# A change to a kernel

A Trainium2 kernel in Tile. Each change is traced through the code before it is run; then its result is given, and at the end why.

## The inputs

From the reference program:

~~~python
D_MODEL = 1024
BATCH = 1
SEQ = 256
DEPTH = 2
GRID_W = 64
CTX_LEN = 256
N_MIXERS = 2
CHUNK = 128
D_FF = 2816
FFN_RES = 0.5
NORM_EPS = 1e-6
N_MOD = 9
M_HEADS = 8
M_DK = D_MODEL // 16
M_DV = D_MODEL // M_HEADS
M_QK = M_HEADS * M_DK
M_V = M_HEADS * M_DV
CONV_W = 5
M_IN = 2 * M_QK + 2 * M_V + 4 * M_HEADS
M_INIT = -1e30
R_HEADS = 4
R_DK = D_MODEL // R_HEADS
R_DV = 2 * R_DK
R_QK = R_HEADS * R_DK
R_V = R_HEADS * R_DV
R_IN = 2 * R_QK + 2 * R_V
ROPE_BASE = 10000.0
N_A = (DEPTH + 1) // 2
N_B = DEPTH // 2
kernel_name = "hybrid_mlstm_retention_macaron_dit"
F32 = jnp.float32
_drawn_inputs = setup_inputs
def setup_inputs(seed: int = 0) -> dict:
    key = jax.random.key(seed)
    ks = jax.random.split(key, 20)
    nrm = lambda k, shape, s: jax.random.normal(k, shape, F32) * s
    x = nrm(ks[0], (BATCH, SEQ, D_MODEL), 1.0)
    c = nrm(ks[1], (BATCH, D_MODEL), 1.0)
    ctx = nrm(ks[2], (BATCH, CTX_LEN, D_MODEL), 1.0)
    c_ctx = nrm(ks[3], (D_MODEL,), 1.0)
    mod_w = nrm(ks[4], (DEPTH, D_MODEL, N_MOD * D_MODEL), 0.5 * D_MODEL ** -0.5)
    mod_b = nrm(ks[5], (DEPTH, N_MOD * D_MODEL), 0.01)
    norm_g = 1.0 + nrm(ks[6], (DEPTH, 3, D_MODEL), 0.01)
    ffn_w13 = nrm(ks[7], (DEPTH, 2, D_MODEL, 2 * D_FF), D_MODEL ** -0.5)
    ffn_w2 = nrm(ks[8], (DEPTH, 2, D_FF, D_MODEL), D_FF ** -0.5)
    m_w_in = nrm(ks[9], (N_A, D_MODEL, M_IN), D_MODEL ** -0.5)
    f_bias = jnp.linspace(3.0, 6.0, M_HEADS, dtype=F32)
    zero_h = jnp.zeros((M_HEADS,), F32)
    m_gate_b = jnp.concatenate([zero_h, f_bias, zero_h, f_bias]) + nrm(ks[10], (N_A, 4 * M_HEADS), 0.1)
    m_conv_w = nrm(ks[11], (N_A, CONV_W, 2 * M_QK), CONV_W ** -0.5)
    m_norm_g = 1.0 + nrm(ks[12], (N_A, M_V), 0.01)
    m_w_out = nrm(ks[13], (N_A, M_V, D_MODEL), M_V ** -0.5)
    r_w_in = nrm(ks[14], (N_B, D_MODEL, R_IN), D_MODEL ** -0.5)
    decay0 = jnp.log(jnp.exp2(5.0 + jnp.arange(R_HEADS, dtype=F32)) - 1.0)
    r_decay = decay0 + nrm(ks[15], (N_B, 2, R_HEADS), 0.05)
    r_norm_g = 1.0 + nrm(ks[16], (N_B, R_V), 0.01)
    r_w_out = nrm(ks[17], (N_B, R_V, D_MODEL), R_V ** -0.5)
    final_g = 1.0 + nrm(ks[18], (D_MODEL,), 0.01)
    return {"x": x, "c": c, "ctx": ctx, "c_ctx": c_ctx, "mod_w": mod_w, "mod_b": mod_b,
            "norm_g": norm_g, "ffn_w13": ffn_w13, "ffn_w2": ffn_w2, "m_w_in": m_w_in,
            "m_gate_b": m_gate_b, "m_conv_w": m_conv_w, "m_norm_g": m_norm_g, "m_w_out": m_w_out,
            "r_w_in": r_w_in, "r_decay": r_decay, "r_norm_g": r_norm_g, "r_w_out": r_w_out,
            "final_g": final_g}
def setup_inputs(seed=0):
    import zlib
    import numpy as np
    out = dict(_drawn_inputs(seed))
    spreads = {}
    factors = {'mod_b': 3.616, 'norm_g': 8.0, 'm_norm_g': 8.0, 'r_norm_g': 8.0, 'final_g': 5.807}
    for name, (base, spread) in spreads.items():
        noise = np.random.default_rng([zlib.crc32(name.encode()), seed]).standard_normal(out[name].shape)
        drawn = base * np.exp(spread * noise) if base else spread * noise
        out[name] = __import__('jax').numpy.asarray(drawn.astype(out[name].dtype))
    for name, factor in factors.items():
        out[name] = (out[name] * factor).astype(out[name].dtype)
    return out
~~~

## The kernel

This version passes the check below. Parts that the changes do not touch are left out, as marked.

~~~python
from contextlib import ExitStack
import numpy as np
import concourse.bacc as bacc
import concourse.bass as bass
import concourse.tile as tile
from concourse import mybir
from concourse.bass_utils import run_bass_kernel_spmd
F32 = mybir.dt.float32
F32R = mybir.dt.float32r
AF = mybir.ActivationFunctionType
ALU = mybir.AluOpType
AX = mybir.AxisListType
PSUM = bass.MemoryType.PSUM
DM = 1024
KT = 8
DFF = 2816
NT = 512
EPS = 1e-6
NEG = -1e30
def shape_consts():
    i = np.arange(128)
    s, t = i[:, None], i[None, :]
# ... lines 23 to 36 left out
    row, col = (tok // 64).astype(np.float32), (tok % 64).astype(np.float32)
# ... lines 38 to 40 left out
def kernel(**inputs):
    A = {k: np.asarray(v) for k, v in inputs.items()}
# ... lines 43 to 66 left out
    dr = {k: nc.dram_tensor(k, v.shape, F32, kind="ExternalInput").ap() for k, v in arrays.items()}
    out = nc.dram_tensor("out", (256, 1024), F32, kind="ExternalOutput").ap()
# ... lines 69 to 72 left out
def build(nc, tc, dr, out):
    V, S, G, TE = nc.vector, nc.scalar, nc.gpsimd, nc.tensor
    es = ExitStack()
    def pool(name, bufs=1, st=es, **k):
        return st.enter_context(tc.tile_pool(name=name, bufs=bufs, **k))
# ... lines 78 to 86 left out
    def bankA():
        return psA.tile([128, 512], F32, name="A", tag="A")
    def bankY():
        return psY.tile([128, 512], F32, name="Y", tag="Y")
    def t2k(dtype=F32, n=512):
        return tmp.tile([128, 520], dtype, name="t", tag="t")[:, :n]
    def in_order():
        return tc.manual_schedule(engines={mybir.EngineType.PE})
    def seg(s):
        return slice(s * 256, s * 256 + 256)
    V.memset(fill.tile([128, 24], F32, name="fill"), 0.0)
    ident = const.tile([128, 128], F32, name="ident")
    nc.gpsimd.dma_start(out=ident, in_=dr["c1"][:, 0:128])
    cst = const.tile([128, 258], F32, name="cst")
    nc.gpsimd.dma_start(out=cst, in_=dr["c1"][:, 128:386])
    up, low = cst[:, 0:128], cst[:, 128:256]
    ones = const.tile([128, 128], F32, name="ones")
    V.memset(ones, 1.0)
    mhalf = const.tile([128, 16], F32, name="mhalf")
    V.memset(mhalf, -0.5)
    VT = const.tile([128, 256], F32, name="VT")
    XT = const.tile([128, KT, NT], F32, name="XT")
    xh = const.tile([128, KT, NT], F32R, name="xh")
    xl = const.tile([128, KT, NT], F32R, name="xl")
    MD = [const.tile([128, 2, 72], F32, name=f"MD{l}") for l in range(2)]
    GP = [const.tile([128, 2, 3, 8], F32, name=f"GP{l}") for l in range(2)]
    GT = [const.tile([128, 2, 3, 8], F32, name=f"GT{l}") for l in range(2)]
    SC = const.tile([128, 32], F32, name="SC")[:, :16]
    NG = VT[:, 16:64]
    FG = VT[:, 64:72]
    CW = VT[:, 72:112]
    MB = VT[:, 112:256]
    def split2(src, hi, lo):
        S.activation(out=hi, in_=src, func=AF.Copy)
        return V.tensor_tensor(out=lo, in0=src, in1=hi.bitcast(F32), op=ALU.subtract)
    def mm3(ps, l, r, first, last):
        TE.matmul(ps, l[0], r[0], start=first, stop=False)
        TE.matmul(ps, l[0], r[1], start=False, stop=False)
        return TE.matmul(ps, l[1], r[0], start=False, stop=last)
    def rstd_of(ms, n, scale):
        a = small.tile([128, 16], F32, name="rsa")[:, :n]
        V.tensor_scalar(out=a, in0=ms, scalar1=scale, scalar2=EPS, op0=ALU.mult, op1=ALU.add)
        b = small.tile([128, 16], F32, name="rsb")[:, :n]
        G.tensor_tensor(out=b, in0=a, in1=mhalf[:, :n], op=ALU.pow)
        return b
    def norm_tile(N, s, k):
        src = XT[:, k, seg(s)]
        keep = k in (0, 6, 7)
        sq = nrm.tile([128, 256], F32, name="nacc" if keep else "nsq", bufs=4 if keep else 2)
        S.activation(out=sq, in_=src, func=AF.Square)
        if keep:
            N.setdefault(s, []).append(sq)
        else:
            G.tensor_tensor(out=N[s][0], in0=N[s][0], in1=sq, op=ALU.add)
    def norm_rstd(N, s, ps):
        for t in range(2):
            for i, a in enumerate(N[s]):
                TE.matmul(ps[:, 256 + t:257 + t], a[:, t * 128:(t + 1) * 128], ones[:, 0:1],
                          start=(i == 0), stop=(i == len(N[s]) - 1))
        return rstd_of(ps[:, 256:258], 2, 1.0 / DM)
    def norm_bcast(r, ps):
        for t in range(2):
            TE.matmul(ps[:, t * 128:(t + 1) * 128], r[:, t:t + 1].to_broadcast([128, 128]), ident,
                      start=True, stop=True)
        return ps[:, 0:256]
# ... lines 152 to 165 left out
    def norm_seg(N, s, l, j):
        ps = bankA() if s == 0 else bankY()
        norm_apply(s, l, j, norm_bcast(norm_rstd(N, s, ps), ps))
    def accum(k, ps, gate, s):
        V.scalar_tensor_tensor(out=XT[:, k, seg(s)], in0=ps, scalar=gate[:, s, k:k + 1], in1=XT[:, k, seg(s)],
                               op0=ALU.mult, op1=ALU.add)
    def mods_finish(l, ns, ws):
        for n in ns[::2]:
            j, e = n // 6, n // 2 % 3
            for w in ws:
                m = MD[l][:, w, n * 4:n * 4 + 8]
                if e == 1:
                    V.scalar_tensor_tensor(out=GP[l][:, w, j], in0=m, scalar=1.0,
                                           in1=NG[:, (l * 3 + j) * 8:(l * 3 + j) * 8 + 8], op0=ALU.add, op1=ALU.mult)
                if e == 2:
                    V.tensor_scalar(out=GT[l][:, w, j], in0=m, scalar1=(1.0 if j == 1 else 0.5), scalar2=None,
                                    op0=ALU.mult)
    def mod_pieces(groups, mp):
        pieces = [(l, g, f) for l, g in groups for f in range(g[0] * 4, g[-1] * 4 + 4)]
        raw = {}
        def need(l, f):
            return (1,) if l == 1 and f >= 40 else (0, 1)
        def load(i):
            l, g, f = pieces[i]
            raw[i] = mp["r"].tile([128, DM], F32, name="mr", tag="mr")
            nc.sync.dma_start(out=raw[i], in_=dr["mod_t"][l, f * 128:(f + 1) * 128, :])
        def add(i):
            l, g, f = pieces[i]
            for q in range(i, min(i + 3, len(pieces))):
                if q not in raw:
                    load(q)
            for w in need(l, f):
                V.tensor_tensor_reduce(out=mp["j"], in0=raw[i], in1=mp["c"][:, w], scale=1.0,
                                       scalar=MB[:, l * 72 + f:l * 72 + f + 1], op0=ALU.mult, op1=ALU.add,
                                       accum_out=MD[l][:, w, f:f + 1])
            if f == g[-1] * 4 + 3:
                for n in g[::2]:
                    mods_finish(l, (n,), need(l, n * 4))
        def piece(i):
            def fn(W):
                with tc.issue_after(state["lo"].ins):
                    add(i)
            return (fn, None, None)
        return [piece(i) for i in range(len(pieces))]
    def spread(res, extra, marks):
        mixed, done = [], 0
        for i, r in enumerate(res):
            mixed.append(r)
            want = 0
            for (i0, n0), (i1, n1) in zip(marks, marks[1:]):
                if i + 1 > i0:
                    want = n0 + (n1 - n0) * (min(i + 1, i1) - i0) // (i1 - i0)
            mixed.extend(extra[done:want])
            done = max(done, want)
        return mixed
    def ffn(l, which, segs, groups, on_tile, on_seg, first="seg"):
# ... lines 222 to 226 left out
        P = {}
# ... lines 228 to 231 left out
        def start(W):
            if groups:
# ... lines 234 to 236 left out
                else:
                    mp["c"] = mc = pool("mc", 1, st).tile([128, 2, DM], F32, name="mc")
                    mp["j"] = pool("mj", 1, st).tile([128, DM], mybir.dt.bfloat16, name="mj")
# ... lines 240 to 242 left out
            if shift:
                G.memset(pool("gf", 1, st).tile([128, shift], F32, name="gf"), 0.0)
# ... lines 245 to 249 left out
        for d0, nd in parts:
            for p in range(d0, d0 + nd, 2):
                sv = {}
                for ab in range(2):
# ... lines 254 to 272 left out
                    def done(p=p, ab=ab, sv=sv):
                        ps = sv["ps", ab]
                        for m in range(2):
                            if ab == 0:
                                sv[m] = P["s"].tile([128, 512], F32, name="s", tag="s")
                                S.activation(out=sv[m][:, a:z], in_=ps[m][:, a:z], func=AF.Silu)
                            else:
                                g = P["s"].tile([128, 512], F32, name="s", tag="s")
                                V.tensor_tensor(out=g[:, a:z], in0=sv[m][:, a:z], in1=ps[m][:, a:z], op=ALU.mult)
                                gh = P["g"].tile([128, 512], F32R, name="gh", tag="gh")
                                gl = P["g"].tile([128, 512], F32R, name="gl", tag="gl")
                                split2(g[:, a:z], gh[:, a:z], gl[:, a:z])
                                gs[p + m] = (gh, gl)
                    def fn(W, half=half, done=done, by_seg=p == 0 and first == "seg" and len(segs) > 1):
                        half(W, 0)
                        if not by_seg:
                            half(W, 1)
                        done()
                    if first == "k" and p == 0:
                        def fn0(W, ab=ab, sv=sv):
                            sv["ps", ab] = U["ps", ab] = {m: bankA() for m in range(2)}
                            first_products[ab](W)
# ... lines 295 to 302 left out
            for mg in range(2):
                Y = {}
# ... lines 305 to 311 left out
                    def products(W, Y, b, e, k0, nk, first, stop, done, Wm=None):
                        for h0 in range(0, nk, 2):
                            for m in range(4):
                                for k in range(h0, h0 + 2):
                                    i = mm3(Y[m][:, b:e], [W(i, k)[:, m * 128:(m + 1) * 128] for i in range(2)],
                                            [x[:, b:e] for x in gs[k0 + k]], first and k == 0, stop and k == nk - 1)
                                if stop and h0 + 2 == nk:
                                    done(m)
                            if h0 == 0 and Wm:
                                Wm.mid()
                        return i
                    def fn(W, k0=k0, nk=nk, mg=mg, Y=Y, f=f, last=last, fin=fin, stop=stop):
                        if f:
                            Y.update({m: bankY() for m in range(4)})
                        def done(m):
                            for s in segs:
                                accum(mg * 4 + m, Y[m][:, seg(s)], GT[l][:, :, j], s)
                                if fin and last:
                                    on_tile(s, mg * 4 + m)
                        products(W, Y, a, z, k0, nk, f, stop, done, W)
                        if last and fin and mg == 1:
                            on_seg(segs[0])
                    def fn0(W, k0=k0, nk=nk, Y=Y):
                        Y.update({m: bankA() for m in range(4)})
                        Y["W"] = W, k0, nk
                        products(W, Y, 0, 256, k0, nk, True, False, None, W)
                    def fn1(W, k0=k0, nk=nk, Y=Y):
                        W0, k00, nk0 = Y["W"]
                        def done(s):
                            def fn(m):
                                accum(4 + m, Y[m][:, seg(s)], GT[l][:, :, j], s)
                                on_tile(s, 4 + m)
                            return fn
# ... lines 345 to 368 left out
        S.activation(out=z, in_=src, func=AF.Abs)
        S.activation(out=z, in_=z, func=AF.Exp, scale=-1.0)
        V.tensor_scalar(out=w, in0=z, scalar1=2.0, scalar2=None, op0=ALU.add)
        V.reciprocal(out=w, in_=w)
        V.tensor_tensor(out=w, in0=w, in1=z, op=ALU.mult)
        V.tensor_tensor(out=q, in0=w, in1=w, op=ALU.mult)
        V.tensor_scalar(out=z, in0=q, scalar1=1.0 / 15, scalar2=1.0 / 13, op0=ALU.mult, op1=ALU.add)
# ... lines 376 to 378 left out
        V.tensor_tensor(out=z, in0=z, in1=w, op=ALU.mult)
        V.tensor_scalar(out=m, in0=src, scalar1=0.0, scalar2=None, op0=ALU.min)
        V.scalar_tensor_tensor(out=dst, in0=z, scalar=-2.0, in1=m, op0=ALU.mult, op1=ALU.add)
    def token_major(W, Y, tt, kh):
        for h0 in (0, 2):
            for t in tt:
                for k in (h0, h0 + 1):
                    kk = kh * 4 + k
                    mm3(Y[t], [z[:, kk, t * 128:(t + 1) * 128] for z in (xh, xl)], (W(0, k), W(1, k)),
                        kk == 0, kk == 7)
            if h0 == 0:
                W.mid()
    def mlstm(on_tile, on_seg):
# ... lines 392 to 394 left out
        X = {}
        def start(W):
# ... lines 397 to 401 left out
            X["gb"] = p.tile([32, 1], F32, name="gb")
            nc.gpsimd.dma_start(out=X["gb"], in_=dr["m_gb"])
            X["q"] = p.tile([128, 4, NT], F32, name="q")
            X["k"] = p.tile([128, 4, NT], F32, name="k")
# ... lines 406 to 408 left out
            wgh = X["p2"].tile([128, KT, 128], F32R, name="b4", tag="b4")
            wgl = X["p2"].tile([128, KT, 128], F32R, name="b4", tag="b4")
# ... lines 411 to 415 left out
        def qk(u):
            src = win[:, u * 256:(u + 1) * 256].rearrange("(k p) c -> p k c", p=128)
            def fn(W):
                pp = {m: bankA() for m in range(2)}
                for b, e in ([(0, 256), (256, 512)] if u == 0 else [(0, 512)]):
                    for hf in range(2):
# ... lines 422 to 428 left out
                for m in range(2):
# ... lines 430 to 432 left out
                    G.memset(pad[:, :, 258:260], 0.0)
                    S.activation(out=pad[:, :, 2:258], in_=pp[m].rearrange("p (s t) -> p s t", s=2), func=AF.Copy)
                    cv = t2k()
                    cs = cv.rearrange("p (s t) -> p s t", s=2)
                    V.tensor_scalar(out=cs, in0=pad[:, :, 0:256], scalar1=CW[:, c:c + 1], scalar2=None, op0=ALU.mult)
                    for w in range(1, 5):
                        V.scalar_tensor_tensor(out=cs, in0=pad[:, :, w:w + 256], scalar=CW[:, w * 8 + c:w * 8 + c + 1],
                                               in1=cs, op0=ALU.mult, op1=ALU.add)
                    S.activation(out=X["q" if c < 4 else "k"][:, c % 4, :], in_=cv, func=AF.Silu)
            return (fn, src, "k")
        def vo(u):
            Y = {}
            r = []
            for kh in range(2):
                src = win[kh * 512:(kh + 1) * 512, 1024 + u * 512:1024 + (u + 1) * 512].rearrange(
                    "(k p) c -> p k c", p=128)
                def fn(W, kh=kh):
                    if kh == 0:
                        for t in range(4):
                            Y[t] = bankY()
                        if u < 2:
                            X["v"][u] = X["p"].tile([128, 4, 4, 129], F32, name=f"v{u}")
                            G.memset(X["v"][u][:, :, :, 128:129], 1.0)
                        else:
                            X["so"][u - 2] = X["p"].tile([128, 4, 512], F32, name=f"so{u}")
                            ng = X["p"].tile([128, 512], F32, name="ng", tag="ng")
# ... lines 459 to 463 left out
                    for t in range(4):
                        if kh == 1:
                            if u < 2:
                                S.activation(out=X["v"][u][:, t, :, 0:128],
                                             in_=Y[t].rearrange("p (h e) -> p h e", h=4), func=AF.Copy)
                            else:
                                so = X["so"][u - 2][:, t, :]
                                S.activation(out=so, in_=Y[t], func=AF.Tanh, scale=0.5)
                                V.scalar_tensor_tensor(out=so, in0=so, scalar=1.0, in1=X["ng"],
                                                       op0=ALU.add, op1=ALU.mult)
                r.append((fn, src, "k"))
            return r
        def wout(hh, u):
            src = dr["m_out"][hh * 512:(hh + 1) * 512, u * 512:(u + 1) * 512].rearrange("(k p) c -> p k c", p=128)
            def products(W, Y, u, b, e, done, Wm=None):
                for h0 in (0, 2):
                    for m in range(4):
                        for k in (h0, h0 + 1):
                            kk = hh * 4 + k
                            i = mm3(Y[m][:, b:e], [W(i, k)[:, m * 128:(m + 1) * 128] for i in range(2)],
                                    (xh[:, kk, b:e], xl[:, kk, b:e]), k == 0, k == 3)
                        if h0:
                            done(u, m, Y[m])
                    if h0 == 0 and Wm:
                        Wm.mid()
                return i
            def done(ss):
                def fn(u, m, y):
                    for s in ss:
                        accum(u * 4 + m, y[:, seg(s)], GT[0][:, :, 1], s)
                        if hh == 1:
                            on_tile(s, u * 4 + m)
                return fn
            def fn(W):
                products(W, {m: bankY() for m in range(4)}, u, 0, 512, done((0, 1)), W)
            def fn0(W):
                X["W"] = W
                products(W, {m: bankA() for m in range(4)}, 0, 0, 256, done((0,)), W)
            def fn1(W):
                W0 = X["W"]
                i = products(W, {m: bankA() for m in range(4)}, 1, 0, 256, done((0,)))
                on_seg(0)
                with tc.issue_after(i.ins):
                    products(W0, {m: bankY() for m in range(4)}, 0, 256, 512, done((1,)))
                    W.mid()
                    products(W, {m: bankY() for m in range(4)}, 1, 256, 512, done((1,)))
                on_seg(1)
            return ((fn, src, "k") if hh == 0 else (fn0, src, "k") if u == 0 else (fn1, src, "k2"))
        def part(f, *a):
            return (lambda W: f(X, *a), None, None)
        res += [qk(0), part(gates), qk(2)] + vo(0) + [qk(1), qk(3)]
        v1, v2, v3 = vo(1), vo(2), vo(3)
        def chain(*f):
            def fn(W):
                with in_order():
                    for g in f[:-1]:
                        g[0](None)
                    f[-1][0](W)
            return (fn,) + f[-1][1:]
        res += [part(ktok, 0), part(states, 0), part(intra, 0, 0)] + v1 + [part(intra, 1, 0)] + v2
        res += [part(ktok, 1)] + v3[:1] + [part(states, 1)] + v3[1:]
        res += [part(fin, 0, 0), part(intra, 0, 1), part(fin, 1, 0), wout(0, 0), chain(part(intra, 1, 1), wout(0, 1)), part(fin, 0, 1),
                part(fin, 1, 1), wout(1, 0), wout(1, 1)]
        res.append((lambda W: st.close(), None, None))
        return res
    def gates(X):
        p = X["p"]
        ps = bankY()
# ... lines 532 to 535 left out
        S.activation(out=gr[:32], in_=ps[:32], func=AF.Identity, bias=X["gb"])
        gb = bankA()
        ps = gb[:, 0:128]
        for t in range(4):
            TE.transpose(ps[:, t * 32:(t + 1) * 32], gr[:32, t * 128:(t + 1) * 128], ident[:32, :32])
        pv = ps.rearrange("p (s c d g) -> p d s g c", s=2, c=2, d=2)
        gt = t2k(n=128)
# ... lines 543 to 547 left out
        lf = p.tile([128, 64], F32, name="lf")
        logsig(lf, fr, 64)
        ps = gb[:, 128:256]
        TE.matmul(ps[:, 0:32], up, lf[:, 0:32], start=True, stop=True)
        TE.matmul(ps[:, 32:64], low, lf[:, 32:64], start=True, stop=True)
        TE.matmul(ps[0:1, 64:128], ones[:, 0:1], lf, start=True, stop=True)
        b = p.tile([128, 64], F32, name="b")
        V.tensor_copy(out=b, in_=ps[:, 0:64])
        bl = p.tile([1, 64], F32, name="bl")
        V.tensor_copy(out=bl, in_=ps[0:1, 64:128])
        a = p.tile([128, 64], F32, name="a")
        V.tensor_tensor(out=a, in0=ig, in1=b, op=ALU.subtract)
        ps = gb[:, 256:448]
        TE.transpose(ps[:64, 0:128], a, ident)
        cmt = t2k()
        cm = [cmt[:64, 0:256], cmt[:64, 256:512]]
        G.memset(cmt[:64], -3e38)
        V.tensor_copy(out=cm[0][:, 64:192], in_=ps[:64, 0:128])
        al = p.tile([64, 1], F32, name="al")
        V.reduce_max(out=al, in_=cm[0][:, 64:192], axis=AX.X)
        TE.matmul(ps[0:1, 128:192], al, ident[:64, :64], start=True, stop=True)
        alr = p.tile([1, 64], F32, name="alr")
        V.tensor_copy(out=alr, in_=ps[0:1, 128:192])
        i = 0
        for d in (1, 2, 4, 8, 16, 32, 64):
            V.tensor_tensor(out=cm[1 - i][0:32, 64:192], in0=cm[i][0:32, 64:192], in1=cm[i][0:32, 64 - d:192 - d],
                            op=ALU.max)
            V.tensor_tensor(out=cm[1 - i][32:64, 64:192], in0=cm[i][32:64, 64:192], in1=cm[i][32:64, 64 + d:192 + d],
                            op=ALU.max)
            i = 1 - i
        cmax = cm[i][:, 64:192]
        rows = p.tile([1, 2, 64], F32, name="rows")
        mp, ml = (rows[:, i].rearrange("p (d s h c) -> p d s c h", d=2, s=2, h=8) for i in range(2))
        blv, alv = (z.rearrange("p (d s h c) -> p d s c h", d=2, s=2, h=8) for z in (bl, alr))
        for d in range(2):
            order = [(n // 2, (n % 2) ^ d) for n in range(4)]
            V.memset(mp[:, d, 0, d], NEG)
            for n, (s, c) in enumerate(order):
                V.tensor_tensor(out=ml[:, d, s, c], in0=mp[:, d, s, c], in1=alv[:, d, s, c], op=ALU.max)
                if n < 3:
                    s2, c2 = order[n + 1]
                    V.tensor_tensor(out=mp[:, d, s2, c2], in0=blv[:, d, s, c], in1=ml[:, d, s, c], op=ALU.add)
        ps = gb[:, 0:129]
        TE.matmul(ps[:, 0:128], ones[0:1, :], rows.rearrange("p a r -> p (a r)"), start=True, stop=True)
        TE.matmul(ps[:64, 128:129], rows[:, 0, :], ones[0:1, 0:1], start=True, stop=True)
        mm = p.tile([128, 128], F32, name="mm")
        V.tensor_copy(out=mm, in_=ps[:, 0:128])
        mpc = p.tile([64, 1], F32, name="mpc")
        V.tensor_copy(out=mpc, in_=ps[:64, 128:129])
        nw = t2k(n=256)[:64].rearrange("p (a t) -> p a t", a=2)
        nm = nw[:, 0]
        V.tensor_scalar(out=nm, in0=cmax, scalar1=mpc, scalar2=-1.0, op0=ALU.max, op1=ALU.mult)
        S.activation(out=nw[:, 1], in_=nm, func=AF.Exp, bias=mpc)
        nwd = [X["dr"].tile([64, 128], F32, name=f"nwd{i}") for i in range(2)]
        for i in range(2):
            nc.gpsimd.dma_start(out=nwd[i], in_=nw[:, i])
        ws = p.tile([128, 64], F32, name="ws")
        V.tensor_tensor(out=ws, in0=a, in1=mm[:, 64:128], op=ALU.subtract)
        S.activation(out=ws, in_=ws, func=AF.Exp)
        wp = p.tile([128, 64], F32, name="wp")
        V.tensor_tensor(out=wp, in0=mm[:, 0:64], in1=mm[:, 64:128], op=ALU.subtract)
        S.activation(out=wp, in_=wp, func=AF.Exp)
        ps = gb[:, 256:320]
        TE.transpose(ps[:, 0:64], nm, ident[:64, :64])
        em = p.tile([128, 64], F32, name="em")
        V.tensor_tensor(out=em, in0=ps[:, 0:64], in1=b, op=ALU.subtract)
        S.activation(out=em, in_=em, func=AF.Exp)
        X.update(a=a, nwd=nwd, ws=ws, wp=wp, em=em)
    def ktok(X, hh):
        kt = X["p"].tile([128, 4, 256], F32, name="kt", tag="kt")
        for tt in range(2):
            ps = bankA()
            for t in range(2):
                for m in range(2):
                    TE.transpose(ps[:, (t * 2 + m) * 128:(t * 2 + m + 1) * 128],
                                 X["k"][:, hh * 2 + m, (tt * 2 + t) * 128:(tt * 2 + t + 1) * 128], ident)
            S.activation(out=kt[:, tt * 2:tt * 2 + 2, :].rearrange("p t c -> p (t c)"), in_=ps, func=AF.Copy)
        X["kt"] = kt
    def states(X, hh):
        kt, v = X["kt"], X["v"][hh]
        for n in range(3):
            for d in range(2):
                s, c = n // 2, (n % 2) ^ d
                t = s * 2 + c
                r0 = d * 32 + s * 16 + hh * 8
                kw = t2k(n=256)
                wsv = X["ws"][:, r0:r0 + 8].rearrange("p (h c) -> p c h", c=2)[:, c]
                V.tensor_tensor(out=kw.rearrange("p (h e) -> p h e", h=4),
                                in0=kt[:, t].rearrange("p (h e) -> p h e", h=4),
                                in1=wsv.unsqueeze(2).to_broadcast([128, 4, 64]), op=ALU.mult)
                C = X["p"].tile([128, 2, 129], F32, name=f"C{d}{n}", tag=f"C{d}{n}")
                ps = bankA()[:, :258].rearrange("p (i e) -> p i e", i=2)
                for h in range(4):
                    o = (h % 2) * 64
                    TE.matmul(ps[o:o + 64, h // 2, :], kw[:, h * 64:(h + 1) * 64], v[:, t, h, :], start=True, stop=True)
                if n == 0:
                    V.tensor_copy(out=C, in_=ps)
                else:
                    for h in range(4):
                        o = (h % 2) * 64
                        r = r0 + h * 2 + c
                        V.scalar_tensor_tensor(out=C[o:o + 64, h // 2, :], in0=X["C", d, n - 1][o:o + 64, h // 2, :],
                                               scalar=X["wp"][o:o + 64, r:r + 1], in1=ps[o:o + 64, h // 2, :],
                                               op0=ALU.mult, op1=ALU.add)
                X["C", d, n] = C
    def intra(X, s, hh):
        q, k, v = X["q"], X["k"], X["v"][hh]
        ti = [slice(s * 256 + c * 128, s * 256 + c * 128 + 128) for c in range(2)]
        sb = []
        for g in range(2):
            ps = bankA()
            o = g * 64
            for i in range(2):
                for c in range(2):
                    x = (i * 2 + c) * 128
                    TE.matmul(ps[:, x:x + 128], k[o:o + 64, hh * 2 + i, ti[c]], q[o:o + 64, hh * 2 + i, ti[c]],
                              start=True, stop=True)
            sb.append(ps.rearrange("p (i t) -> p i t", i=2))
        hs = X["p2"].tile([128, 2, 4, 128], F32, name="hs", tag="hs")
        X["hs"][s, hh] = hs
        for d in range(2):
            r0 = d * 32 + s * 16 + hh * 8
            E = X["p2"].tile([128, 8, 128], F32, name="b4", tag="b4")
            nc.gpsimd.dma_start(out=E, in_=X["nwd"][0][r0:r0 + 8].partition_broadcast(128))
            WI = t2k().rearrange("p (i t) -> p i t", i=2)
            for g in range(2):
                nc.gpsimd.dma_start(
                    out=WI[g * 64:g * 64 + 64],
                    in_=X["nwd"][1][r0:r0 + 8].rearrange("(i g c) t -> g i (c t)", g=2, c=2)[g].partition_broadcast(64))
            sg = 1 - 2 * d
            G.affine_select(out=E, in_=E, pattern=[[0, 8], [sg, 128]], base=0, channel_multiplier=-sg,
                            compare_op=ALU.is_ge, fill=NEG)
            for x in range(8):
                S.activation(out=E[:, x], in_=E[:, x], func=AF.Exp, bias=X["a"][:, r0 + x:r0 + x + 1])
            Ev = E.rearrange("p (i g c) t -> p g i (c t)", i=2, g=2)
            for g in range(2):
                V.scalar_tensor_tensor(out=Ev[:, g], in0=sb[g], scalar=0.125, in1=Ev[:, g], op0=ALU.mult, op1=ALU.mult)
            V.scalar_tensor_tensor(out=WI, in0=q[:, hh * 2:hh * 2 + 2, seg(s)], scalar=0.125, in1=WI,
                                   op0=ALU.mult, op1=ALU.mult)
            emv = X["em"][:, r0:r0 + 8].rearrange("p (i g c) -> p g c i", i=2, g=2)
            for c in range(2):
                n = s * 2 + (c ^ d)
                hv = hs[:, c].rearrange("p (i g) e -> p g i e", g=2)
                for g in range(2):
                    o = g * 64
                    ps = bankA()[:, :258].rearrange("p (i e) -> p i e", i=2)
                    with in_order():
                        for i in range(2):
                            TE.matmul(ps[:, i, :], E[:, i * 4 + g * 2 + c], v[:, s * 2 + c, 2 * i + g, :],
                                      start=True, stop=(n == 0))
                            if n:
                                TE.matmul(ps[:, i, :], WI[o:o + 64, i, c * 128:c * 128 + 128], X["C", d, n - 1][o:o + 64, i],
                                          start=False, stop=True)
                    dn = small.tile([128, 2], F32, name="dn")
                    S.activation(out=dn, in_=ps[:, :, 128], func=AF.Abs)
                    V.tensor_tensor(out=dn, in0=dn, in1=emv[:, g, c], op=ALU.max)
                    V.reciprocal(out=dn, in_=dn)
                    hg = hv[:, g]
                    for i in range(2):
                        if d == 0:
                            S.activation(out=hg[:, i, :], in_=ps[:, i, 0:128], func=AF.Copy, scale=dn[:, i:i + 1])
                        else:
                            V.scalar_tensor_tensor(out=hg[:, i, :], in0=ps[:, i, 0:128], scalar=dn[:, i:i + 1],
                                                   in1=hg[:, i, :], op0=ALU.mult, op1=ALU.add)
    def fin(X, s, hh):
        hs = X["hs"][s, hh]
        hx = hs.rearrange("p c h e -> p (c h) e")
        bs = small.tile([128, 8, 6], F32, name="bst")
        mv = small.tile([128, 8, 2], F32, name="bmv")
        for h in range(8):
            V.bn_stats(out=bs[:, h, :], in_=hx[:, h, :])
            V.bn_aggr(out=mv[:, h, :], in_=bs[:, h, :])
        r = rstd_of(mv[:, :, 1], 8, 1.0)
        nb = small.tile([128, 8], F32, name="nb")
        V.scalar_tensor_tensor(out=nb, in0=mv[:, :, 0], scalar=-1.0, in1=r, op0=ALU.mult, op1=ALU.mult)
        for h in range(8):
            if h % 2:
                V.tensor_scalar(out=hx[:, h, :], in0=hx[:, h, :], scalar1=r[:, h:h + 1], scalar2=nb[:, h:h + 1],
                                op0=ALU.mult, op1=ALU.add)
            else:
                S.activation(out=hx[:, h, :], in_=hx[:, h, :], func=AF.Identity, scale=r[:, h:h + 1],
                             bias=nb[:, h:h + 1])
        for c in range(2):
            t = s * 2 + c
            hf = hs[:, c].rearrange("p h e -> p (h e)")
            G.tensor_tensor(out=hf, in0=hf, in1=X["so"][hh][:, t, :], op=ALU.mult)
            ps = bankA()
            for h in range(4):
                TE.transpose(ps[:, h * 128:(h + 1) * 128], hs[:, c, h, :], ident)
            pv = ps.rearrange("p (h t) -> p h t", h=4)
            tk = slice(t * 128, (t + 1) * 128)
            split2(pv, xh[:, hh * 4:hh * 4 + 4, tk], xl[:, hh * 4:hh * 4 + 4, tk])
    def retention(on_tile, on_seg):
        win = dr["r_in"]
        st = ExitStack()
        res = []
        X = {}
        def start(W):
            X["p"] = p = pool("rx", 1, st)
            X["p2"] = pool("rx2", 2, st)
            tb = p.tile([128, 2048], F32, name="tb")
# ... lines 749 to 752 left out
            dec = p.tile([128, 8], F32, name="dec")
            nc.sync.dma_start(out=dec, in_=dr["r_dec"].to_broadcast([128, 8]))
            lg = p.tile([128, 8], F32, name="lg")
            logsig(lg, dec, 8)
            nl = p.tile([128, 8], F32, name="nl")
            V.tensor_scalar(out=nl[:, 0:4], in0=lg[:, 0:4], scalar1=-128.0, scalar2=None, op0=ALU.mult)
            V.tensor_scalar(out=nl[:, 4:8], in0=lg[:, 4:8], scalar1=128.0, scalar2=None, op0=ALU.mult)
            X["lg"], X["nl"] = lg, nl
        res.append((start, None, None))
        def pair(name, shape):
            return [X["p"].tile(shape, F32R, name=name + z, tag=name + z) for z in "hl"]
        def rope(hl, pe, po):
            r = t2k()
            dst = r.rearrange("p (e t) -> p e t", e=2)
            t = [t2k(n=256) for _ in range(2)]
            V.tensor_tensor(out=t[0], in0=pe, in1=X["cos"], op=ALU.mult)
            V.tensor_tensor(out=t[1], in0=po, in1=X["sin"], op=ALU.mult)
            G.tensor_tensor(out=dst[:, 0, :], in0=t[0], in1=t[1], op=ALU.subtract)
            t = [t2k(n=256) for _ in range(2)]
            V.tensor_tensor(out=t[0], in0=pe, in1=X["sin"], op=ALU.mult)
            V.tensor_tensor(out=t[1], in0=po, in1=X["cos"], op=ALU.mult)
            G.tensor_tensor(out=dst[:, 1, :], in0=t[0], in1=t[1], op=ALU.add)
            split2(dst, *hl)
        def proj_k(h):
            X[h] = H = {}
            def fn(W):
                H["k"] = pair("k", [128, 2, NT])
                pp = [bankA() for _ in range(2)]
                for b, z in ([(0, 256), (256, 512)] if h == 0 else [(0, 512)]):
                    for hf in range(2):
# ... lines 783 to 793 left out
        def proj_q(h):
            H = X[h]
            def fn(W):
                H["q"] = pair("q", [128, 2, 256])
                pp = [bankA() for _ in range(2)]
                for hf in range(2):
                    for e in range(2):
                        for k in range(hf * 4, hf * 4 + 4):
                            mm3(pp[e][:, 0:256], [W(i, k)[:, e, :] for i in range(2)],
                                (xh[:, k, 256:512], xl[:, k, 256:512]), k == 0, k == KT - 1)
                    if hf == 0:
                        W.mid()
                rope(H["q"], pp[0][:, 0:256], pp[1][:, 0:256])
            return (fn, win[:, h * 256:(h + 1) * 256].rearrange("(k p) c -> p k c", p=128), "eo")
        def proj_vg(h, vg):
            H = X[h]
            c0, tt = ((2048, (0, 1, 2, 3)), (4096, (2, 3)))[vg]
            Y = {}
            r = []
            for kh in range(2):
                src = win[kh * 512:(kh + 1) * 512, c0 + h * 512:c0 + (h + 1) * 512].rearrange("(k p) c -> p k c", p=128)
                def fn(W, kh=kh):
                    if kh == 0:
                        if vg == 0:
                            H["v"] = pair("v", [128, 4, 512])
                        else:
                            H["g"] = X["p2"].tile([128, 2, 512], F32, name="g", tag="g")
                            H["ng"] = X["p2"].tile([128, 512], F32, name="ng", tag="ng")
# ... lines 822 to 826 left out
                    for t in tt:
                        if kh == 1:
                            if vg == 0:
                                split2(Y[t], *(z[:, t, :] for z in H["v"]))
                            else:
                                g = H["g"][:, t - 2, :]
                                S.activation(out=g, in_=Y[t], func=AF.Silu)
                                G.tensor_tensor(out=g, in0=g, in1=H["ng"], op=ALU.mult)
                r.append((fn, src, "k"))
            return r
        def decay(h):
            def fn(W):
                D = X["p"].tile([128, 4, 256], F32, name="D", tag="D")
                lg0, lg1 = X["lg"][:, h:h + 1], X["lg"][:, 4 + h:5 + h]
                for i in range(2):
                    t = t2k(n=256)
                    kw0 = dict(bias=X["nl"][:, h:h + 1]) if i else {}
                    kw1 = dict(bias=X["nl"][:, 4 + h:5 + h]) if i else {}
                    S.activation(out=D[:, i, :], in_=X["a0"], func=AF.Exp, scale=lg0, **kw0)
                    S.activation(out=t, in_=X["b0"], func=AF.Exp, scale=lg1, **kw1)
                    G.tensor_tensor(out=D[:, i, :], in0=D[:, i, :], in1=t, op=ALU.add)
                dx = D[:, 2:4, :].rearrange("p a t -> p (a t)")
                t = t2k()
                S.activation(out=dx, in_=X["pos"], func=AF.Exp, scale=lg0)
                S.activation(out=t, in_=X["neg"], func=AF.Exp, scale=lg1)
                G.tensor_tensor(out=dx, in0=dx, in1=t, op=ALU.mult)
                for i in range(2):
                    z = D[:, 2 + i, i * 128:(i + 1) * 128]
                    G.tensor_tensor(out=z, in0=z, in1=ident, op=ALU.add)
                X[h]["D"] = D
            return (fn, None, None)
        def scores(h):
            def fn(W):
                H = X[h]
                q, k, D = H["q"], H["k"], H["D"]
                H["P"] = pair("P", [128, 4, 256])
                for b in range(2):
                    ps = bankA()
                    with in_order():
                        for i in range(2):
                            s_ = slice((b * 2 + i) * 128, (b * 2 + i + 1) * 128)
# ... lines 868 to 876 left out
        def values(h):
            def fn(W):
                H = X[h]
                H["y"] = {}
                for t in range(2):
# ... lines 882 to 885 left out
                    bs = small.tile([128, 6], F32, name="rst")
                    mv = small.tile([128, 2], F32, name="rmv")
# ... lines 888 to 890 left out
                    y = X["p2"].tile([128, 512], F32, name="y", tag="y")
# ... lines 892 to 895 left out
        def turn(h):
            def fn(W):
                H = X[h]
                yh = X["p2"].tile([128, 4, 256], F32R, name="yh", tag="yh")
                yl = X["p2"].tile([128, 4, 256], F32R, name="yl", tag="yl")
                for t in range(2):
                    ps = bankA()
                    for m in range(4):
                        X["last"] = TE.transpose(ps[:, m * 128:(m + 1) * 128], H["y"][t][:, m * 128:(m + 1) * 128], ident)
                    pv = ps.rearrange("p (m t) -> p m t", m=4)
                    split2(pv, yh[:, :, t * 128:(t + 1) * 128], yl[:, :, t * 128:(t + 1) * 128])
                H["yT"] = (yh, yl)
            return (fn, None, None)
        def outp(h):
            r = []
            for u in range(2):
                src = dr["r_out"][h * 512:(h + 1) * 512, u * 512:(u + 1) * 512].rearrange("(k p) c -> p k c", p=128)
                def fn(W, u=u):
                    yh, yl = X[h]["yT"]
                    ps = {m: bankA()[:, :256] for m in range(4)}
                    for h0 in (0, 2):
                        for m in range(4):
# ... lines 918 to 926 left out
                    if h == 3 and u == 1:
                        on_seg(1)
                r.append((fn, src, "k"))
            return r
        def behind(step):
            def fn(W):
                with tc.issue_after(X["last"].ins):
                    step[0](W)
            return (fn,) + step[1:]
        for h in range(4):
            res += [proj_k(h), decay(h), proj_q(h)]
            if h:
                res.append(turn(h - 1))
            v = proj_vg(h, 0)
            g = proj_vg(h, 1)
# ... lines 942 to 952 left out
    U = {}
    def mod_load(k):
        U["w", k] = w = U["pw"].tile([128, 2, DM], F32, name="w", tag="w")
        nc.sync.dma_start(out=w[:, 1], in_=dr["mod_t"][0, k * 128:(k + 1) * 128, :])
        nc.sync.dma_start(out=w[:, 0], in_=dr["mod_s"][k])
    def first_load(n, h):
        src = steps[wsteps[n]][1]
        if h == 0:
            raw[n] = raws.tile([128, 2048], F32, name="raw", tag="raw")
        nc.sync.dma_start(out=raw[n][:, h * 1024:(h + 1) * 1024].rearrange("p (a b) -> p a b", a=4),
                          in_=src[:, h * 4:h * 4 + 4])
    def scale_sums(k):
        U["m", k] = ps = bankY()[:, :2]
        for c in range(KT):
            TE.matmul(ps, U["w", k][:, 0, c * 128:(c + 1) * 128], SC.rearrange("p (w k) -> p k w", w=2)[:, c],
                      start=(c == 0), stop=(c == KT - 1))
    def shift_sum(k, s):
        V.tensor_tensor_reduce(out=U["mj"], in0=U["w", k][:, 1], in1=U["mc"][:, s], scale=1.0, scalar=MB[:, k:k + 1],
                               op0=ALU.mult, op1=ALU.add, accum_out=MD[0][:, s, k:k + 1])
    def scaled(k):
        V.tensor_scalar(out=MD[0][:, :, 8 + k], in0=U["m", k], scalar1=MB[:, 8 + k:9 + k], scalar2=None, op0=ALU.add)
        V.tensor_scalar(out=GP[0][:, :, 0, k], in0=MD[0][:, :, 8 + k], scalar1=1.0, scalar2=NG[:, k:k + 1],
                        op0=ALU.add, op1=ALU.mult)
    def shifted(k):
        t = U["t"][k]
        for s in range(2):
            S.activation(out=t[:, seg(s)], in_=t[:, seg(s)], func=AF.Identity, scale=GP[0][:, s, 0, k:k + 1],
                         bias=MD[0][:, s, k:k + 1])
        U["hi", k] = S.activation(out=xh[:, k, :], in_=t, func=AF.Copy)
    def low_part(k):
        U["lo", k] = V.tensor_tensor(out=xl[:, k, :], in0=U["t"][k], in1=xh[:, k, :].bitcast(F32), op=ALU.subtract)
    def first_k(ab, k):
        for m in range(2):
            mm3(U["ps", ab][m], [U["W", ab](i, k)[:, m * 128:(m + 1) * 128] for i in range(2)],
                (xh[:, k, :], xl[:, k, :]), k == 0, k == KT - 1)
    def first_stage():
# ... lines 989 to 991 left out
        U["mc"] = mc = pc.tile([128, 2, DM], F32, name="mc")
        U["mj"] = pc.tile([128, DM], mybir.dt.bfloat16, name="mj")
        row = raws.tile([128, 2048], F32, name="raw", tag="raw")[0:1]
# ... lines 995 to 1011 left out
        def silu(i):
            S.activation(out=mc[:, i // 2, i % 2 * 512:i % 2 * 512 + 512], in_=bk[i], func=AF.Silu)
        silu(0)
        S.activation(out=SC, in_=VT[:, 0:16], func=AF.Silu)
        acc = p.tile([128, NT], F32, name="acc")
# ... lines 1017 to 1023 left out
        ps = bankY()
# ... lines 1025 to 1030 left out
        ps = bankY()
# ... lines 1032 to 1034 left out
        U["t"] = [p.tile([128, NT], F32, name=f"x{k}") for k in range(KT)]
        V.tensor_tensor(out=U["t"][0], in0=XT[:, 0, :], in1=ps, op=ALU.mult)
        split(0, 0)
        shifted(0)
        bc = p.tile([128, NT], F32, name="bc")
        S.activation(out=bc, in_=ps, func=AF.Copy)
        low_part(0)
        V.tensor_tensor(out=U["t"][1], in0=XT[:, 1, :], in1=ps, op=ALU.mult)
# ... lines 1043 to 1072 left out
    def first_a(W):
        U["W", 0] = W
    def first_b(W):
        U["W", 1] = W
        E = mybir.EngineType
        with tc.manual_schedule(engines={E.PE, E.Activation, E.DVE, E.Pool, E.SP}):
            first_stage()
    first_products = (first_a, first_b)
    def tail_tile(s, k):
        norm_tile(N6, s, k)
        y = t2k(n=256)
        V.tensor_scalar(out=y, in0=XT[:, k, 256:512], scalar1=FG[:, k:k + 1], scalar2=None, op0=ALU.mult)
        for t in range(2):
            if k % 4 == 0:
                U["o", t, k // 4] = bankA()
            TE.transpose(U["o", t, k // 4][:, (k % 4) * 128:(k % 4 + 1) * 128], y[:, t * 128:(t + 1) * 128], ident)
    def tail_seg(s):
        r = norm_rstd(N6, 1, bankY())
        for t in range(2):
            o = tmp.tile([128, 520], F32, name="t", tag="t")[:, :512], tmp.tile([128, 520], F32, name="t", tag="t")[:, :512]
            for h in range(2):
                if h:
                    V.tensor_scalar(out=o[h], in0=U["o", t, h], scalar1=r[:, t:t + 1], scalar2=None, op0=ALU.mult)
                else:
                    S.activation(out=o[h], in_=U["o", t, h], func=AF.Copy, scale=r[:, t:t + 1])
                nc.sync.dma_start(out=out[t * 128:(t + 1) * 128, h * 512:(h + 1) * 512], in_=o[h])
    def into(N, l, j):
        return (lambda s, k: norm_tile(N, s, k)), (lambda s: norm_seg(N, s, l, j))
    both = (0, 1)
# ... lines 1102 to 1112 left out
    AHEAD = 3
    def load(n):
        _, src, mode = steps[wsteps[n]]
        a, b = src.shape[1], src.shape[2]
        r = raws.tile([128, 2048], F32, name="raw", tag="raw")
        nc.sync.dma_start(out=r[:, :a * b].rearrange("p (a b) -> p a b", a=a), in_=src)
        raw[n] = r
    def split(n, half):
        _, src, mode = steps[wsteps[n]]
# ... lines 1122 to 1125 left out
        hi = wsp.tile([128, 1024], F32R, name="wh", tag="wh")[:, :na * b]
        lo = wsp.tile([128, 1024], F32R, name="wl", tag="wl")[:, :na * b]
# ... lines 1128 to 1142 left out
    def split_to(h):
        while state["split"] < len(todo) and 2 * todo[state["split"]][0] + todo[state["split"]][1] < h:
            if todo[state["split"]][0] >= state["loaded"]:
                break
            split(*todo[state["split"]])
            state["split"] += 1
    class Unit:
        def __init__(self, n, src):
            self.n, self.per = n, 1024 // src.shape[2]
        def __call__(self, z, k):
            return halves[self.n, k // self.per][z][:, k % self.per]
        def mid(self):
            split_to(2 * self.n + 4)
    for i, (fn, src, mode) in enumerate(steps):
# ... lines 1157 to 1175 left out
~~~

## The check

Each version is built for the chip and then run in the instruction-level simulator with its race detector on. The run must end, and the outputs must be finite and agree with the reference within bounds. A version can fail by a data race, a semaphore race, a deadlock, NaN or inf, wrong values, a read of memory that it has not written, or a refusal by the build. The simulator fills memory that was never written with NaN and refuses most reads of bytes that still belong to an earlier tile. Tile gives a tile its slot at its first write; tiles of one tag take their slots in the order in which the code first writes them, while other ready work may be reordered; a deadlock over slots is found when the kernel is built. The race detector takes semaphore waits and drains, with what follows from them, as order. Queue order serves between TensorE's matmuls and transposes, except in the row-tile case below; on another engine it does not order a compute instruction's write after an earlier compute instruction's read, whatever the distance. It also counts as data races, when nothing orders them, two engines on one PSUM bank and 32-partition quadrant, reads included; two matmuls from different row tiles of one tiling mode into one bank and quadrant; and two Pool instructions in which different Q7 cores both read or both write the same 16 partitions, the cores being counted from each operand's start partition. A wait on an engine's compute instruction covers its earlier compute instructions. Most reads of SBUF or PSUM bytes last written under another tensor's name are refused, padding included.

## Change 1, to the kernel above

~~~diff
--- before.py
+++ after.py
@@ -653,16 +653,15 @@
     def intra(X, s, hh):
         q, k, v = X["q"], X["k"], X["v"][hh]
         ti = [slice(s * 256 + c * 128, s * 256 + c * 128 + 128) for c in range(2)]
-        sb = []
-        for g in range(2):
-            ps = bankA()
-            o = g * 64
+        sb = [bankA() for _ in range(2)]
+        with in_order():
             for i in range(2):
                 for c in range(2):
-                    x = (i * 2 + c) * 128
-                    TE.matmul(ps[:, x:x + 128], k[o:o + 64, hh * 2 + i, ti[c]], q[o:o + 64, hh * 2 + i, ti[c]],
-                              start=True, stop=True)
-            sb.append(ps.rearrange("p (i t) -> p i t", i=2))
+                    for g in range(2):
+                        x, o = (i * 2 + c) * 128, g * 64
+                        TE.matmul(sb[g][:, x:x + 128], k[o:o + 64, hh * 2 + i, ti[c]], q[o:o + 64, hh * 2 + i, ti[c]],
+                                  start=True, stop=True)
+        sb = [ps.rearrange("p (i t) -> p i t", i=2) for ps in sb]
         hs = X["p2"].tile([128, 2, 4, 128], F32, name="hs", tag="hs")
         X["hs"][s, hh] = hs
         for d in range(2):
@@ -688,26 +687,28 @@
             for c in range(2):
                 n = s * 2 + (c ^ d)
                 hv = hs[:, c].rearrange("p (i g) e -> p g i e", g=2)
+                pb = [bankA()[:, :258].rearrange("p (i e) -> p i e", i=2) for _ in range(2)]
+                with in_order():
+                    for g in range(2):
+                        for i in range(2):
+                            TE.matmul(pb[g][:, i, :], E[:, i * 4 + g * 2 + c], v[:, s * 2 + c, 2 * i + g, :],
+                                      start=(i == 0 or n == 0), stop=(n == 0))
+                    for i in range(2 * (n > 0)):
+                        for g in range(2):
+                            o = g * 64
+                            TE.matmul(pb[g][:, i, :], WI[o:o + 64, i, c * 128:c * 128 + 128], X["C", d, n - 1][o:o + 64, i],
+                                      start=False, stop=(i == 1))
                 for g in range(2):
-                    o = g * 64
-                    ps = bankA()[:, :258].rearrange("p (i e) -> p i e", i=2)
-                    with in_order():
-                        for i in range(2):
-                            TE.matmul(ps[:, i, :], E[:, i * 4 + g * 2 + c], v[:, s * 2 + c, 2 * i + g, :],
-                                      start=True, stop=(n == 0))
-                            if n:
-                                TE.matmul(ps[:, i, :], WI[o:o + 64, i, c * 128:c * 128 + 128], X["C", d, n - 1][o:o + 64, i],
-                                          start=False, stop=True)
                     dn = small.tile([128, 2], F32, name="dn")
-                    S.activation(out=dn, in_=ps[:, :, 128], func=AF.Abs)
+                    S.activation(out=dn, in_=pb[g][:, :, 128], func=AF.Abs)
                     V.tensor_tensor(out=dn, in0=dn, in1=emv[:, g, c], op=ALU.max)
                     V.reciprocal(out=dn, in_=dn)
                     hg = hv[:, g]
                     for i in range(2):
                         if d == 0:
-                            S.activation(out=hg[:, i, :], in_=ps[:, i, 0:128], func=AF.Copy, scale=dn[:, i:i + 1])
+                            S.activation(out=hg[:, i, :], in_=pb[g][:, i, 0:128], func=AF.Copy, scale=dn[:, i:i + 1])
                         else:
-                            V.scalar_tensor_tensor(out=hg[:, i, :], in0=ps[:, i, 0:128], scalar=dn[:, i:i + 1],
+                            V.scalar_tensor_tensor(out=hg[:, i, :], in0=pb[g][:, i, 0:128], scalar=dn[:, i:i + 1],
                                                    in1=hg[:, i, :], op0=ALU.mult, op1=ALU.add)
     def fin(X, s, hh):
         hs = X["hs"][s, hh]
~~~

### Trace

**Step 1. The diff, hunk by hunk.**
- Hunk 1 (`intra`, scores): both `bankA()` tiles `sb[0]`, `sb[1]` (pool `psA`, tag "A", [128, 512] fp32, one bank each) are requested up front. The eight score matmuls go inside `in_order()` with g innermost, so the banks alternate. Operands `k[o:o+64]`, `q[o:o+64]`, columns `x` and the flags are unchanged.
- Hunk 2a (`intra`, output matmuls): two tiles `pb[0]`, `pb[1]` (tag "A", view [128, 2, 129]) are taken per c. All four `E·v` matmuls come first, then four `WI·C` matmuls when n > 0. The flags become `start=(i == 0 or n == 0)` and `stop=(i == 1)` on the second set.
- Hunk 2b: the readers (Abs, Copy, `scalar_tensor_tensor`) read `pb[g]` in place of `ps`, after all the matmuls of that c.

**Step 2. Score matmuls, run by hand (s=0, hh=0).**
- Trip 1: i=0, c=0, g=0 writes `sb[0][:, 0:128]` from partitions 0–63.
- Trip 2: g=1 writes `sb[1][:, 0:128]` from partitions 64–127.
- Middle: i=1, c=0 gives x=256, `k[.., 1, ti[0]]`.
- Last: i=1, c=1, g=1 writes `sb[1][:, 384:512]`.

Do two row tiles meet in one bank? K=64 operands at o=0 and o=64 are different row tiles and may overlap in the array. `o = g * 64` and the destination `sb[g]` use the same g, so row tile 0 writes only `sb[0]` and row tile 64 only `sb[1]`. These are two live tiles and hence two banks. No collision arises between them.

Do repeated `start=True` flags in one bank harm earlier blocks? The Trainium skill, "PSUM — Partial Sum Buffer", states that `first_mm` clears the written-bits of the bank, not the data. Nothing accumulates here, so all four 128-column blocks keep their values. The view `"p (i t)"` with i=2 gives t = c·128 + token, which matches `x = (i*2+c)*128` and `Ev[:, g]` of shape (i, (c t)).

**Step 3. Output matmuls, n = 0 (s=0, c=d).** `range(2 * (n > 0))` is `range(0)`, so no `WI` matmul is issued and `X["C", d, -1]` is never touched. Every `E·v` matmul has start=True, stop=True. `pb[g][:, 0]` covers columns 0–128 and `pb[g][:, 1]` columns 129–257, 1032 bytes in a 2048-byte bank. Each output is a plain overwrite with the right value.

**Step 4. Output matmuls, n > 0 (s=0, d=0, c=1, n=1), bits followed for `pb[0]`.**
- a. `E[:, 1]·v[:, 1, 0]`, start=True: clears the bits of the bank on all four quadrants (M=128), writes columns 0–128 and sets their bits.
- b. `E[:, 5]·v[:, 1, 2]`, start=False: columns 129–257 have clear bits after (a), so it overwrites and sets them.
- c, d. The same pair goes into `pb[1]` with `E[:, 3]`, `E[:, 7]` and heads 1 and 3. The start in (c) clears only the bank of `pb[1]`.
- e. i=0, g=0: `WI[0:64, 0, 128:256]`·`C[0:64, 0]` adds onto columns 0–128, bits set.
- f. i=0, g=1: adds into `pb[1]` columns 0–128.
- g, h. i=1: add onto columns 129–257 of each bank.

Would stale data enter (b)? Only if its bits were set, and (a) cleared the whole bank just before it. The same skill page names this idiom as working: `first_mm` on the first matmul in the bank × quadrant only, with disjoint columns. It needs (a) issued before (b), and `with in_order():` fixes the TensorE order. Matmuls complete in program order according to the Trainium skill, "TensorE: Matmul & The Clock Gate". Had (b) kept start=True, (e) would overwrite; the condition `i == 0 or n == 0` excludes that. The last trip (s=1, d=1, c=1, n=2, and c=0, n=3 with `C[1, 2]`) has the same shape, and `states` builds C for n = 0..2, so index n−1 exists.

**Step 5. Start and stop pairing.** For n > 0 each bank sees one start (a), two unflagged matmuls (b, e) and one stop (g), forming one well-nested group per bank. `last_mm` has no effect on the data. Matmul (b) is the first write to its columns and has no start. The simulator follows the written-bits, so it overwrites what these columns held and does not add to it. All of columns 0–257 are written under the tile's name before any reader, so no unwritten byte is read.

**Step 6. Row tiles in hunk 2a.** (e) and (g) use row tile 0 into `pb[0]`; (f) and (h) use row tile 64 into `pb[1]`. Each bank sees one 64-row tile only. The K=128 `E·v` matmuls and the K=64 `WI·C` matmuls share a bank, but they are of different tiling modes, and the check counts only different row tiles of one mode. Across c, a bank may be reused by the other g. That is a new tile in a released slot, whose first write (a) waits for the ScalarE and VectorE readers, which waited on the earlier matmuls. The chain of semaphores orders them.

**Step 7. Slots of tag "A".** Before the change `intra` held `sb[0]`, `sb[1]` (live until the `in0=sb[g]` reads at d=1) plus one `ps`: three slots in code order. After it, d=0 holds `sb[0]`, `sb[1]`, `pb[0]`, `pb[1]`. In the fixed order (c) precedes (e) and (g), and `pb[0]` is released only after those, so `pb[0]` and `pb[1]` need two slots at once, beside `sb[0]` and `sb[1]` while those are held.

The pool definition is in left-out lines 78–86. The printed code bounds it: `fn0` in `wout` runs `products(W, {m: bankA() for m in range(4)}, ...)`, where all four banks are written at h0=0 and finished at h0=2. `tail_tile` also keeps four `U["o", t, k // 4]` until `tail_seg`. So at least four slots exist, and `bankY` needs four likewise, filling the eight banks.

Does another "A" tile outlive its step into `intra`? The tiles of `qk`, `ktok`, `states` and `fin` are read within their step. `gb` in `gates` is last read for `em`, which depends on nothing in `intra`. `wout(0, 0)` uses `bankY` for hh=0. All four slots become free without help from `intra`.

For c=1, the new `pb` pair may have to wait for the readers of the c=0 pair. Those readers need the c=0 matmuls, `em`, `dn` and, at d=1, the `hs` data written at d=0, all earlier in program order. No cycle forms, only less overlap.

**Step 8. `chain(part(intra, 1, 1), wout(0, 1))`.** `intra` runs there inside an outer `in_order()`, so TensorE follows code order: scores, then per c the eight matmuls. Each slot wait points to ScalarE or VectorE work on earlier matmuls. The nested `in_order()` of hunk 1 adds no ordering beyond the outer one, since both fix code order on the same engine.

**Step 9. Readers.** `S.activation(out=dn, in_=pb[g][:, :, 128], func=AF.Abs)` reads both i columns and so waits for (g) or (h), the last writes to that bank. At d=1 VectorE reads `pb[g]` with `scalar=dn`, which follows the ScalarE Abs through `max` and `reciprocal`, so the two engines are ordered on the bank. Each instruction has one PSUM tensor input, and GpSimd touches none. A read of `pb[0]` while (h) writes `pb[1]` involves different banks.

**Step 10. Weighing.** No fault follows from the printed lines. The riskiest new access is matmul (b), a first write without start; it is closed by `start=(i == 0 or n == 0)` on (a) under `with in_order():`. Next is the demand for four "A" slots, which the four-bank use in `wout` shows to be exactly available. A stricter group check or an unseen long-lived "A" tile remains a small risk. The version is expected to pass.

Verdict before the run: it passes the check (chance of passing: 83 in 100).

### Result

The version passed the check. It also gave the right result on a Trainium2 chip.

## Why change 1 passed

A near version failed with a data race:

~~~text
PsumBankConflict: PSUM bank conflict (core 0): PE WRITE(A_3815) and the earlier PE WRITE(A_3815) both use PSUM bank 0, partitions 0-31, and nothing orders them: the earlier instruction is PE instruction #2237 and engine PE is only synchronized with PE instructions through #2226. PSUM collision: two Tensor Engine matmuls from different row tiles (stationary operands at SBUF partitions 0 and 64, tiling mode 64x128) write the same PSUM bank quadrant (partitions 0-127 and 0-127) without ordering. The PE array runs different row tiles of one tiling mode concurrently; on trn2 this is NRT error 1004 (PSUM_COLLISION) at 4 or more fp32 columns per matmul and silently wrong sums at 1-2 columns.
[cut]
~~~

From that version to this one:

~~~diff
--- before.py
+++ after.py
@@ -684,30 +684,31 @@
             V.scalar_tensor_tensor(out=WI, in0=q[:, hh * 2:hh * 2 + 2, seg(s)], scalar=0.125, in1=WI,
                                    op0=ALU.mult, op1=ALU.mult)
-            emv = X["em"][:, r0:r0 + 8].rearrange("p (i g c) -> p i c g", i=2, g=2)
+            emv = X["em"][:, r0:r0 + 8].rearrange("p (i g c) -> p g c i", i=2, g=2)
             for c in range(2):
                 n = s * 2 + (c ^ d)
-                pb = [bankA()[:, :258].rearrange("p (g e) -> p g e", g=2) for _ in range(2)]
+                hv = hs[:, c].rearrange("p (i g) e -> p g i e", g=2)
+                pb = [bankA()[:, :258].rearrange("p (i e) -> p i e", i=2) for _ in range(2)]
                 with in_order():
-                    for i in range(2):
-                        for g in range(2):
-                            TE.matmul(pb[i][:, g, :], E[:, i * 4 + g * 2 + c], v[:, s * 2 + c, 2 * i + g, :],
-                                      start=(g == 0 or n == 0), stop=(n == 0))
+                    for g in range(2):
+                        for i in range(2):
+                            TE.matmul(pb[g][:, i, :], E[:, i * 4 + g * 2 + c], v[:, s * 2 + c, 2 * i + g, :],
+                                      start=(i == 0 or n == 0), stop=(n == 0))
                     for i in range(2 * (n > 0)):
                         for g in range(2):
                             o = g * 64
-                            TE.matmul(pb[i][:, g, :], WI[o:o + 64, i, c * 128:c * 128 + 128], X["C", d, n - 1][o:o + 64, i],
-                                      start=False, stop=(g == 1))
-                for i in range(2):
+                            TE.matmul(pb[g][:, i, :], WI[o:o + 64, i, c * 128:c * 128 + 128], X["C", d, n - 1][o:o + 64, i],
+                                      start=False, stop=(i == 1))
+                for g in range(2):
                     dn = small.tile([128, 2], F32, name="dn")
-                    S.activation(out=dn, in_=pb[i][:, :, 128], func=AF.Abs)
-                    V.tensor_tensor(out=dn, in0=dn, in1=emv[:, i, c], op=ALU.max)
+                    S.activation(out=dn, in_=pb[g][:, :, 128], func=AF.Abs)
+                    V.tensor_tensor(out=dn, in0=dn, in1=emv[:, g, c], op=ALU.max)
                     V.reciprocal(out=dn, in_=dn)
-                    hg = hs[:, c, 2 * i:2 * i + 2]
-                    for g in range(2):
+                    hg = hv[:, g]
+                    for i in range(2):
                         if d == 0:
-                            S.activation(out=hg[:, g, :], in_=pb[i][:, g, 0:128], func=AF.Copy, scale=dn[:, g:g + 1])
+                            S.activation(out=hg[:, i, :], in_=pb[g][:, i, 0:128], func=AF.Copy, scale=dn[:, i:i + 1])
                         else:
-                            V.scalar_tensor_tensor(out=hg[:, g, :], in0=pb[i][:, g, 0:128], scalar=dn[:, g:g + 1],
-                                                   in1=hg[:, g, :], op0=ALU.mult, op1=ALU.add)
+                            V.scalar_tensor_tensor(out=hg[:, i, :], in0=pb[g][:, i, 0:128], scalar=dn[:, i:i + 1],
+                                                   in1=hg[:, i, :], op0=ALU.mult, op1=ALU.add)
     def fin(X, s, hh):
         hs = X["hs"][s, hh]
~~~

The most fragile place is the interleaved set of K=64 matmuls `WI[o:o + 64, i, ...]`·`X["C", d, n - 1][o:o + 64, i]`, with `o = g * 64` and g innermost, so consecutive matmuls alternate between operands at partitions 0 and 64. The deciding rule is stated in the check and in the Trainium skill, "PSUM — Partial Sum Buffer": different row tiles of one tiling mode must not write one bank and quadrant unsynchronised, and queue order does not serve. The destination `pb[g][:, i, :]` takes its bank from the same g, so each bank sees one row tile.

The near version wrote `pb[i][:, g, :]`: for a fixed i, both row tiles went into one tile. The message names two PE writes to one tile, `A_3815`, "stationary operands at SBUF partitions 0 and 64, tiling mode 64x128". It does not print source lines, but the pair is two of those `WI` matmuls: they are the only 64-row matmuls in the differing lines, and the other lines passed unchanged. Each writes 129 fp32 columns, above the 4 at which message and skill page agree on error 1004. `in_order()` stood in that version too and did not prevent it.

The second risk, the write without start at i=1, is held by `start=(i == 0 or n == 0)`; other flag choices: not run.

The trace in hindsight. Step 6 decided it, tying row tile 0 to `pb[0]` and row tile 64 to `pb[1]`; step 2 did the same for `sb[g]`, and step 4 closed the written-bits. Step 7 rested on the left-out pool definition: four "A" slots were inferred from `fn0` and `tail_tile`, and four for `bankY` were stated without naming a line (`fn` in `wout` takes four). Step 8 took the behaviour of nested `in_order()` as given. The pass settles both doubts of step 10, a stricter group check and an unseen long-lived "A" tile; the chip run supports the single start per bank. Step 10 ranked the start flag first, while the near version failed on the row-tile pairing.

To carry over. When K=64 matmuls from partitions 0 and 64 are interleaved, check that the index choosing the partition offset also chooses the PSUM tile, since TensorE order does not separate row tiles in one bank. When two sums are open at once in one bank and quadrant, check that only the first matmul issued there has `start=True` before later ones accumulate.
